# A change to a kernel

A Trainium2 kernel in raw Bass. Each change is traced through the code before it is run; then its result is given, and at the end why.

## The inputs

From the reference program:

~~~python
D_MODEL = 1024
BATCH = 1
SEQ = 256
DEPTH = 2
GRID_W = 64
HEAD_DIM = 64
ATTN_HEADS = 8
ATTN_KV_HEADS = 2
ATTN_WIDTH = ATTN_HEADS * HEAD_DIM
KV_WIDTH = ATTN_KV_HEADS * HEAD_DIM
HY_HEADS = 4
HY_WIDTH = HY_HEADS * HEAD_DIM
HY_ORDER = 2
FN_GROUPS = 4
FN_WIDTH = FN_GROUPS * HEAD_DIM
D_MIX = ATTN_WIDTH + HY_WIDTH + FN_WIDTH
HY_PROJ = (HY_ORDER + 1) * HY_WIDTH
IN_COLS = ATTN_WIDTH + 2 * KV_WIDTH + HY_PROJ + FN_WIDTH
Q_BLOCK = 128
ROPE_THETA = 10000.0
SHORT_CONV = 3
HY_BANDS = 8
HY_POS_FEATS = 1 + 2 * HY_BANDS
HY_FILTER_WIDTH = 64
HY_FILTERS = HY_ORDER * 2 * HY_WIDTH
HY_FAST_DECAY_PCT = 0.3
HY_SLOW_DECAY_PCT = 1.5
HY_DECAY_TARGET = 1e-2
PEER_KEYS = 128
PEER_EXPERTS = PEER_KEYS * PEER_KEYS
PEER_HEADS = 8
PEER_DK = 256
PEER_TOPK = 16
PEER_TOKEN_BLOCK = 128
EPS = 1e-6
kernel_name = 'hybrid_attn_hyena_fnet_peer_encoder'
_drawn_inputs = setup_inputs
def setup_inputs(seed: int = 0) -> dict:
    key = jax.random.key(seed)
    ks = jax.random.split(key, 32)
    def nrm(k, shape, scale):
        return jax.random.normal(k, shape, jnp.float32) * scale
    def gain(k, shape):
        return 1.0 + 0.02 * jax.random.normal(k, shape, jnp.float32)
    return {
        'x': nrm(ks[0], (BATCH, SEQ, D_MODEL), 1.0),
        'norm1_g': gain(ks[1], (DEPTH, D_MODEL)),
        'w_in': nrm(ks[2], (DEPTH, D_MODEL, IN_COLS), D_MODEL ** -0.5),
        'q_norm_g': gain(ks[3], (DEPTH, HEAD_DIM)),
        'k_norm_g': gain(ks[4], (DEPTH, HEAD_DIM)),
        'hy_conv_w': nrm(ks[5], (DEPTH, SHORT_CONV, HY_PROJ), SHORT_CONV ** -0.5),
        'hy_conv_b': nrm(ks[6], (DEPTH, HY_PROJ), 0.02),
        'hy_w1': nrm(ks[7], (DEPTH, HY_POS_FEATS, HY_FILTER_WIDTH), HY_POS_FEATS ** -0.5),
        'hy_b1': nrm(ks[8], (DEPTH, HY_FILTER_WIDTH), 0.02),
        'hy_freq1': gain(ks[9], (DEPTH, HY_FILTER_WIDTH)),
        'hy_w2': nrm(ks[10], (DEPTH, HY_FILTER_WIDTH, HY_FILTER_WIDTH), HY_FILTER_WIDTH ** -0.5),
        'hy_b2': nrm(ks[11], (DEPTH, HY_FILTER_WIDTH), 0.02),
        'hy_freq2': gain(ks[12], (DEPTH, HY_FILTER_WIDTH)),
        'hy_w3': nrm(ks[13], (DEPTH, HY_FILTER_WIDTH, HY_FILTERS), HY_FILTER_WIDTH ** -0.5),
        'hy_bias': nrm(ks[14], (DEPTH, HY_ORDER, HY_WIDTH), 0.1),
        'fn_w': nrm(ks[15], (DEPTH, FN_GROUPS, HEAD_DIM, HEAD_DIM), HEAD_DIM ** -0.5),
        'fn_b': nrm(ks[16], (DEPTH, FN_WIDTH), 0.02),
        'mix_norm_g': gain(ks[17], (DEPTH, D_MIX)),
        'w_out': nrm(ks[18], (DEPTH, D_MIX, D_MODEL), D_MIX ** -0.5),
        'norm2_g': gain(ks[19], (DEPTH, D_MODEL)),
        'peer_w_query': nrm(ks[20], (DEPTH, D_MODEL, PEER_HEADS * PEER_DK), D_MODEL ** -0.5),
        'peer_sub_keys': nrm(ks[21], (DEPTH, 2, PEER_HEADS, PEER_KEYS, PEER_DK // 2), (PEER_DK // 2) ** -0.5),
        'peer_u': nrm(ks[22], (DEPTH, PEER_EXPERTS, D_MODEL), D_MODEL ** -0.5),
        'peer_v': nrm(ks[23], (DEPTH, PEER_EXPERTS, D_MODEL), PEER_HEADS ** -0.5),
        'final_g': gain(ks[24], (D_MODEL,)),
    }
def setup_inputs(seed=0):
    import zlib
    import numpy as np
    out = dict(_drawn_inputs(seed))
    spreads = {}
    factors = {'hy_freq2': 2.676, 'final_g': 2.815}
    for name, (base, spread) in spreads.items():
        noise = np.random.default_rng([zlib.crc32(name.encode()), seed]).standard_normal(out[name].shape)
        drawn = base * np.exp(spread * noise) if base else spread * noise
        out[name] = __import__('jax').numpy.asarray(drawn.astype(out[name].dtype))
    for name, factor in factors.items():
        out[name] = (out[name] * factor).astype(out[name].dtype)
    return out
~~~

## The kernel

This version passes the check below. Parts that the changes do not touch are left out, as marked.

~~~python
from contextlib import ExitStack
import concourse.bass as bass
from concourse import mybir
ALU = mybir.AluOpType
ACT = mybir.ActivationFunctionType
AX = mybir.AxisListType
F32 = mybir.dt.float32
F32R = mybir.dt.float32r
BF16 = mybir.dt.bfloat16
U32 = mybir.dt.uint32
P = 128
DEPTH = 2
SEQ = 256
D = 1024
TB = SEQ // P
DT = D // P
HEAD = 64
HEADS, KV_HEADS = 8, 2
# ... lines 19 to 22 left out
PH, KEYS, TOPK = 8, 128, 16
# ... lines 24 to 35 left out
KC = {"ident": 0, "iota": 128, "ones": 256, "cos": 384, "sin": 512, "neg_half": 640, "not_first": 641, "iota16": 642}
# ... lines 37 to 51 left out
XN = 19712
# ... lines 53 to 60 left out
B0, A0, O0, Q0, U0, V0, TILES = 0, 8, 16, 24, 40, 168, 296
OUT_ORDER = (6, 7, 0, 1, 2, 3, 4, 5)
EARLY = 48
# ... lines 64 to 66 left out
LO_POOL = 2 * (O0 + 8) + 2 * EARLY + 2 * GROUPS
LO_DVE = 2 * TILES - LO_POOL
UNIT_BANKS = (4, 6, 4, 6)
FNET_BANKS, ATTN_BANKS, HYENA_BANKS = ((4, 5), (6, 7)), ((1, 2), (3, 0)), ((4, 5), (6, 7))
# ... lines 71 to 76 left out
        self.sem, self.per_layer = sem, per_layer
def at(signal, layer, count):
    return signal.sem, layer * signal.per_layer + count
def hybrid_encoder(nc, x_in, w_proj, sub_keys, tab_u, tab_v, pvec, pmat, gain_qk, kconst, cfilter,
                   cdft, final_g, out):
    with ExitStack() as ctx:
        def sb(name, shape, dt=F32):
            return ctx.enter_context(nc.sbuf_tensor(name, shape, dt))
        def sig(name, per_layer):
            return Signal(ctx.enter_context(nc.semaphore(name)), per_layer)
        work = sb("work", [P, P, SEQ])
        x = sb("x", [P, TB, D])
        x_hl = sb("x_hl", [P, DT, 2, SEQ], F32R)
        raw = sb("raw", [P, 4, D])
        tab_hi = sb("tab_hi", [P, 2, D], F32R)
        tab_lo = sb("tab_lo", [P, 2, D], F32R)
# ... lines 93 to 101 left out
        dist_abs = sb("dist_abs", [P, 4, P])
        sums = sb("sums", [P, 2, 2, SEQ])
        ps = ctx.enter_context(nc.psum_tensor("ps", [P, 8, 512], F32))
        x_hi, x_lo = x_hl[:, :, 0, :], x_hl[:, :, 1, :]
        workf = work[:, :, :].rearrange("p j t -> p (j t)")
        onef = onehot[:, :, :].rearrange("p s c -> p (s c)")
        w_halves = w_words[:, :, :].bitcast(BF16).rearrange("p t (k e) -> p t k e", e=2)
        rows = [onehot[:, s, 0:8 * P].rearrange("p (t k c) -> p t k c", t=4, k=2) for s in range(2)]
# ... lines 110 to 115 stand in the diff
            return workf[:, start:start + n]
        ident = kc[:, KC["ident"]:KC["ident"] + P]
        iota = kc[:, KC["iota"]:KC["iota"] + P]
        ones = kc[:, KC["ones"]:KC["ones"] + P]
        cos_r = kc[:, KC["cos"]:KC["cos"] + TB * HEAD].rearrange("p (b d) -> p b d", b=TB)
# ... lines 121 to 123 left out
        def par(name, i=0, rows=P):
            return pv[0:rows, PV[name] + i:PV[name] + i + 1]
        ss = small[:, 0:2]
        rinv = small[:, 2:4]
        ss4 = small[:, 60:64]
# ... lines 129 to 160 left out
        xn = area(XN, 2048).rearrange("p (b d) -> p b d", b=TB)
# ... lines 162 to 190 left out
        best = onef[:, 1536:1792].rearrange("p (b h n) -> p b h n", b=TB, h=PH)
# ... lines 192 to 209 left out
        hi_done = sig("hi_done", 2 * TILES)
        lo_pool = sig("lo_pool", LO_POOL)
        lo_dve = sig("lo_dve", LO_DVE)
        half_used = sig("half_used", 2 * TILES)
# ... lines 214 to 226 left out
        f_scaled = sig("f_scaled", 1)
        spec_ready = sig("spec_ready", 4)
        part_done = sig("part_done", 4)
        spec_done = sig("spec_done", 1)
        rope_tab_done = sig("rope_tab_done", 1)
# ... lines 232 to 241 stand in the diff
        qkv_done = sig("qkv_done", TB)
        qk_sq = sig("qk_sq", 4)
        conv_done = sig("conv_done", 3)
        fold_done = sig("fold_done", 2)
        zT_ready = sig("zT_ready", 2)
# ... lines 247 to 279 left out
        out_added = sig("out_added", 12)
# ... lines 281 to 286 left out
        gate_exp = sig("gate_exp", 1)
# ... lines 288 to 315 left out
        def half(buf, n, h, width=512):
            return buf[:, n % buf.shape[1], h * width:(h + 1) * width]
# ... lines 318 to 327 left out
        def _(sp):
# ... lines 329 to 372 left out
            for l in range(DEPTH):
# ... lines 374 to 395 left out
                for n in range(4):
                    slot_free(U0 + n)
                    sp.dma_start(raw[:, n, :], tab_u[l, n, :, :]).then_inc(raw_in[n].sem, 16)
                def load_tile(j, table, signal, offset, s=None):
                    slot = j % 4 if s is None else s
                    sp.wait_ge(*at(signal, l, j * 2 + offset - 6))
                    sp.dma_start(raw[:, slot, :], table[l, j, :, :]).then_inc(raw_in[slot].sem, 16)
# ... lines 403 to 428 left out
            sp.wait_ge(*at(whi_done, DEPTH - 1, (8192 + D) // SEQ))
            sp.wait_ge(*at(wlo_done, DEPTH - 1, (8192 + D) // SEQ))
            sp.dma_start(area(8192, D), final_g[:, :]).then_inc(fg_in.sem, 16)
            for b in range(TB):
                for h in range(2):
                    col = slice(h * 512, (h + 1) * 512)
                    sp.wait_ge(fin.sem, 2 * b + h + 1)
                    sp.dma_start(out[b * P:(b + 1) * P, col], xn[:, b, col]).then_inc(out_written.sem, 16)
# ... lines 437 to 445 left out
        def _(pe):
            mm, tr = nc.tensor.matmul, nc.tensor.transpose
            pe.wait_ge(const_in.sem, 16)
            for l in range(DEPTH):
# ... lines 450 to 452 left out
                def keep_clock(n, bank):
                    for _ in range(n):
                        mm(ps[:, bank, 0:P], ident, ident, start=True, stop=True)
# ... lines 456 to 463 left out
                def filter_taps(m, banks):
                    pe.wait_ge(*at(params_in, m, 16 * PARAM_PIECES))
                    pe.wait_ge(*at(sine_done, m, 2))
                    for n in range(2):
                        for b in range(TB):
                            rows = slice(64 * b, 64 * (b + 1))
                            last = mm(ps[:, banks[b] + n, :], f_h2[rows, b * P:(b + 1) * P],
# ... lines 471 to 473 left out
                def filter_norm(m, bank):
                    pe.wait_ge(*at(filt_total, m, 1))
                    for n in range(4):
                        last = mm(ps[:, bank, n:n + 1], f_total[:, n * P:(n + 1) * P], ones[:, 0:1], start=True, stop=True)
                    last.then_inc(f_norm_ready.sem, 1)
                def filter_spectrum(n, bank):
                    m, src = ((hcos, f_sum), (hsin, f_dif))[n // 2]
                    mm(ps[:, bank, :], m[:, n % 2, :], src[:, n % 2, :, :], start=True, stop=True)\
                        .then_inc(spec_ready.sem, 1)
                def fnet_matrix(m, bank):
                    pe.wait_ge(*at(params_in, m, 16 * PARAM_PIECES))
                    for n, name in enumerate(("bc", "bs")):
                        last = mm(ps[:, bank, n * 256:(n + 1) * 256], fc[:, CF[name]:CF[name] + P],
                                  fm[:, PM["fw"]:PM["fw"] + 256], start=True, stop=True)
                    last.then_inc(fn_m_ready.sem, 1)
                def transpose_x(done, first):
                    for b in range(TB):
                        pe.wait_ge(*at(xn_done, l, done + b + 1))
                        for k in (0, 4, 1, 5, 2, 6, 3, 7):
                            last = tr(ps[:, first + k % 4, (k // 4) * 256 + b * P:(k // 4) * 256 + (b + 1) * P],
# ... lines 494 to 499 stand in the diff
                        for c in range(4 * h, 4 * h + 4):
                            if k == 0 and c in (2, 4):
                                pe.wait_ge(*at(part_done, l, 2 + c // 2))
                            if k == 0 and c == 6:
                                pe.wait_ge(*at(f_mean, l, 1))
                            bank = ps[:, c // 2, (c % 2) * 256:(c % 2) * 256 + 256]
                            col = slice((c % 4) * P, (c % 4 + 1) * P)
                            hi, lo = half(tab_hi, A0 + k, h)[:, col], half(tab_lo, A0 + k, h)[:, col]
                            mm(bank, hi, x_lo[:, k, :], start=(k == 0 and c % 2 == 0), stop=False,
                               skip_group_check=True)
                            mm(bank, hi, x_hi[:, k, :], start=False, stop=False, skip_group_check=True)
                            last = mm(bank, lo, x_hi[:, k, :], start=False, stop=(k == DT - 1), skip_group_check=True)
                        last.then_inc(half_used.sem, 1)
                def qkv(k):
                    pe.wait_ge(*at(h_hi, l, k + 1))
                    if k:
                        pe.wait_ge(*at(h_lo, l, k + 1))
                    for h in range(2):
                        in_halves(B0 + k, h)
                        hi, lo = half(tab_hi, B0 + k, h, 384), half(tab_lo, B0 + k, h, 384)
                        for b in range(TB):
                            tok = slice(b * P, (b + 1) * P)
                            bank = ps[:, 4 + 2 * b + h, 0:384]
                            mm(bank, x_hi[:, k, tok], lo, start=(k == 0), stop=False)
                            mm(bank, x_hi[:, k, tok], hi, start=False, stop=False)
                            if k == 0 and h == 0 and b == 0:
                                pe.wait_ge(*at(h_lo, l, 1))
                            last = mm(bank, x_lo[:, k, tok], hi, start=False, stop=(k == DT - 1))
                        last.then_inc(half_used.sem, 1)
                if l == 0:
# ... lines 530 to 541 left out
                    pe.wait_ge(*at(h_lo, l, DT))
# ... lines 543 to 566 left out
                pe.wait_ge(*at(h_lo, l, DT))
# ... lines 568 to 671 left out
                def output_tile(n, banks, before=None):
                    c, first, final = OUT_ORDER[n], n in (0, 2), n in (1, 5)
                    for h, b in ((h, b) for h in range(2) for b in range(TB)):
# ... lines 675 to 684 left out
                        if b == 1:
                            last.then_inc(half_used.sem, 1)
                def output_last():
                    for b in range(TB):
                        tok = slice(b * P, (b + 1) * P)
                        for n in (6, 7):
                            c = OUT_ORDER[n]
                            for h in range(2):
# ... lines 693 to 701 left out
                                if b == 1:
                                    last.then_inc(half_used.sem, 1)
# ... lines 704 to 741 left out
                for n in range(3, 6):
                    output_tile(n, ATTN_BANKS)
                pe.wait_ge(*at(out_added, l, 4))
                pe.wait_ge(*at(hyena_sq, l, 1))
                group_sums(4, 6, HYENA_SUMS)
# ... lines 747 to 757 stand in the diff
                    for h in range(2):
                        in_halves(Q0 + n, h)
                        for c in range(4):
                            tile = part * 8 + h * 4 + c
                            bank = ps[:, tile // 2, (tile % 2) * 256:(tile % 2) * 256 + 256]
                            col = slice(c * P, (c + 1) * P)
                            hi, lo = half(tab_hi, Q0 + n, h)[:, col], half(tab_lo, Q0 + n, h)[:, col]
                            mm(bank, hi, x_hi[:, k, :], start=(k == 0 and c % 2 == 0), stop=False,
                               skip_group_check=True)
                            mm(bank, lo, x_hi[:, k, :], start=False, stop=False, skip_group_check=True)
                            if n == 0 and h == 0 and c == 0:
                                pe.wait_ge(*at(h_lo, l, DT + 1))
                            last = mm(bank, hi, x_lo[:, k, :], start=False, stop=(k == DT - 1), skip_group_check=True)
                        last.then_inc(half_used.sem, 1)
                pe.wait_ge(*at(subk_in, l, 16))
                pe.wait_ge(*at(query_act, l, 4))
                for part, b in ((0, 0), (0, 1), (1, 0), (1, 1)):
# ... lines 775 to 778 left out
                    for c in range(8 * part, 8 * part + 8):
                        last = mm(ps[:, 4 * b + c // 4, (c % 4) * P:(c % 4 + 1) * P],
# ... lines 781 to 783 left out
                def u_tile(i, s, signal, offset):
                    j = i * 4 + s
                    for h in range(2):
                        pe.wait_ge(*at(signal, l, j * 2 + offset + h + 1))
                        for k in range(4):
                            col = slice(k * P, (k + 1) * P)
# ... lines 790 to 794 left out
                        last.then_inc(half_used.sem, 1)
# ... lines 796 to 800 left out
                def gates(i, s, first):
# ... lines 802 to 806 left out
                    for t in range(4):
                        gate = ps[:, 4 + s % 2, t * P:(t + 1) * P]
                        for n, (word, end) in enumerate(PARTS):
                            last = mm(gate, columns[s % 2][:, t, :], row_halves[s % 2][:, t, word, :, end],
                                      start=(n == 0), stop=(n == 2))
                    last.then_inc(gates_ready.sem, 1)
                def u_gates(i, first=False):
                    for s in range(4):
# ... lines 815 to 817 left out
                        u_tile(i, s, lo_pool, LO_G)
                        if s % 2:
                            gates(i, s - 1, first)
                            gates(i, s, first)
                def u_tail(i):
                    for s in range(4):
# ... lines 824 to 829 stand in the diff
                u_product(EARLY // 4, False, lo_dve, LO_U)
                pe.wait_ge(*at(topk_done, l, 1))
                for n in range(3):
                    for b in range(TB):
                        last = tr(ps[:, 4 + n // 2, (n % 2) * 256 + b * P:(n % 2) * 256 + (b + 1) * P],
                                  chosen[:, n, b, :], ident)
                last.then_inc(picksT_ready.sem, 1)
                u_product(EARLY // 4 + 1, False, lo_dve, LO_U)
                pe.wait_ge(*at(picksT_done, l, 1))
                u_gates(GATE0 // 4, first=True)
                with pe.Fori(GATE0 // 4 + 1, GATE1 // 4) as i:
                    u_gates(i)
                with pe.Fori(GATE1 // 4, 32) as i:
                    u_tail(i)
                def v_product(i, first, final):
                    for s in range(4):
# ... lines 846 to 851 left out
                        for h, b in order:
# ... lines 853 to 862 left out
                            if b == 1:
                                last.then_inc(half_used.sem, 1)
# ... lines 865 to 889 left out
        def _(act):
            fn = nc.scalar.activation
            act.wait_ge(table_kept.sem, 1)
            fn(small[:, 125:126], small[:, 124:125], ACT.Square)
            for l in range(DEPTH):
                def upper(n, h, width=512):
                    if n >= 2:
                        act.wait_ge(*at(half_used, l, 2 * n - 2 if n in (A0, A0 + 1) else 2 * n + h - 3))
                    if h == 0:
                        act.wait_ge(*at(raw_in[n % 4], l, 16 * (n // 4 + 1)))
                    fn(half(tab_hi, n, h, width), half(raw, n, h, width), ACT.Copy).then_inc(hi_done.sem, 1)
                def square_sums():
                    for b in range(TB):
                        act.wait_ge(*at(layer_done, l, b + 1))
                        fn(x_lo[:, b * 4:(b + 1) * 4, :], x[:, b, :].rearrange("p (k t) -> p k t", k=4), ACT.Square,
                           accum_out=ss[:, b:b + 1]).then_inc(sq_sum.sem, 1)
                def transposed_upper(gain, done, first):
                    for k in range(DT):
                        if k < 4:
                            act.wait_ge(*at(xT_ready, l, done // 2 + k + 1))
                        else:
# ... lines 911 to 916 stand in the diff
                    act.wait_ge(*at(spec_ready, l, n + 1))
                    fn(spec_part[:, n, :], ps[:, bank, :], ACT.Copy).then_inc(part_done.sem, 1)
                def first_upper(h):
                    act.wait_ge(*at(half_used, l, h - 3))
                    upper(0, h, 384)
# ... lines 922 to 935 left out
                def sine(m, n):
                    act.wait_ge(*at(sine_arg, m, n + 1))
                    rows = slice(0, (64, P)[n])
                    fn((f_h1, f_h2)[n][rows, :], arg[rows, :], ACT.Sin).then_inc(sine_done.sem, 1)
                def filter_squares(m, b):
                    act.wait_ge(*at(filt_done, m, b + 1))
                    fn(filt_sq[:, b, :, :, :], filt[:, b, :, :, :], ACT.Square).then_inc(filt_sq_done.sem, 1)
# ... lines 943 to 960 left out
                act.wait_ge(*at(half_used, l, 2 * (B0 + DT)))
                for h, b in ((1, 0), (1, 1), (0, 0), (0, 1)):
# ... lines 963 to 965 left out
                    fn(rope[:, start:start + cols], ps[:, 4 + 2 * b + h, 0:cols], ACT.Square).then_inc(qk_sq.sem, 1)
# ... lines 967 to 976 left out
                for b in range(TB):
                    for g in range(KV_HEADS):
                        start = b * 640 + A_W + g * HEAD
                        last = fn(k_twice[:, b, g, :, :], rope[:, start:start + HEAD].rearrange("p (a d) -> p a d", a=1)
                                  .broadcast_to([P, 2, HEAD]), ACT.Copy,
                                  scale=r20[:, 10 * b + HEADS + g:10 * b + HEADS + g + 1])
# ... lines 983 to 985 left out
                for g, dst in ((3, k_t), (0, q_t[:, 0:2, :]), (1, q_t[:, 2:4, :])):
                    act.wait_ge(*at(qkT_ready, l, (2, 3, 0, 1)[g]))
                    fn(dst, ps[:, 4 + g, :].rearrange("p (k t) -> p k t", k=2), ACT.Copy,
                       scale=1.0 if g == 3 else float(HEAD) ** 0.5).then_inc(qkT_done.sem, 1)
                upper(13, 0)
                upper(13, 1)
                def exponentials(u):
                    act.wait_ge(*at(max_done, l, u + 1))
                    for s in range(4):
                        head = 10 * (u // 2) + 2 * s + u % 2
                        last = fn(probs[u][:, s, :],
                                  ps[:, UNIT_BANKS[u] + s // 2, (s % 2) * 256:(s % 2) * 256 + 256], ACT.Exp,
                                  bias=nmx[:, 4 * u + s:4 * u + s + 1], scale=r20[:, head:head + 1],
                                  accum_out=rs[:, 4 * u + s:4 * u + s + 1])
# ... lines 1000 to 1007 left out
                act.wait_ge(*at(half_used, l, 2 * (A0 + DT)))
                def channels_taken(g):
                    if g == 3:
                        fn(fn_u, ps[:, 3, :].rearrange("p (k t) -> p k t", k=2), ACT.Copy).then_inc(chan_done.sem, 1)
                    else:
                        fn(p_t[:, 2 * g:2 * g + 2, 1:257], ps[:, g, :].rearrange("p (k t) -> p k t", k=2),
                           ACT.Copy).then_inc(chan_done.sem, 1)
                def z_transposed(o):
                    act.wait_ge(*at(zT_ready, l, o + 1))
                    fn(z_t, ps[:, 0, :].rearrange("p (b c) -> p b c", b=TB), ACT.Copy).then_inc(zT_done.sem, 1)
# ... lines 1018 to 1024 left out
                def probs_transposed(u):
                    act.wait_ge(*at(pT_ready, l, u + 1))
                    fn(probs_t[:, u, 0, :, :], ps[:, UNIT_BANKS[u], :].rearrange("p (s q) -> p s q", q=P),
                       ACT.Copy).then_inc(pT_act.sem, 1)
                def attention_out(b):
                    act.wait_ge(*at(attn_ready, l, 2 * b + 2))
                    fn(mixed_sq[:, 0:4, b * P:(b + 1) * P], ps[:, 3, :].rearrange("p (k q) -> p k q", k=4),
                       ACT.Square).then_inc(attn_sq.sem, 1)
                    for k in range(4):
                        last = fn(x_hi[:, k, b * P:(b + 1) * P], ps[:, 3, k * P:(k + 1) * P], ACT.Copy,
                                  scale=par("gm", k))
# ... lines 1036 to 1045 left out
                for b in range(TB):
                    act.wait_ge(*at(fn1_ready, l, b + 1))
                    fn(fn_p[:, b, :, :, :], ps[:, 3 - b, :].rearrange("p (q m c) -> p q m c", q=2, m=2),
                       ACT.Copy).then_inc(fn1_done.sem, 1)
# ... lines 1050 to 1057 left out
                for q in range(2):
                    last = fn(fn_u[:, q, :], ps[:, 4, q * 256:(q + 1) * 256], ACT.Identity, bias=par("fb", q))
                last.then_inc(fn2_done.sem, 1)
                act.wait_ge(*at(fn2_done, l, 1))
                for q in range(2):
                    last = fn(x_hi[:, 6 + q, :], fn_u[:, q, :], ACT.Copy, scale=par("gm", 6 + q))
                last.then_inc(mix_hi.sem, 1)
                fn(mixed_sq[:, 6:8, :], fn_u, ACT.Square).then_inc(fnet_sq.sem, 1)
# ... lines 1066 to 1071 left out
                fn(mixed_sq[:, 4:6, :], conv[:, 0:2, :], ACT.Square).then_inc(hyena_sq.sem, 1)
                for q in range(2):
                    last = fn(x_hi[:, 4 + q, :], conv[:, q, :], ACT.Copy, scale=par("gm", 4 + q))
                last.then_inc(mix_hi.sem, 1)
                output_upper(4)
                for n in range(5, 8):
# ... lines 1078 to 1092 stand in the diff
                    fn(query_t[:, 2 * g:2 * g + 2, :], ps[:, g, :].rearrange("p (k t) -> p k t", k=2),
                       ACT.Copy).then_inc(query_act.sem, 1)
# ... lines 1095 to 1102 stand in the diff
                       ACT.Copy).then_inc(scores_act.sem, 1)
                def u_upper(i, s):
                    for h in range(2):
                        act.wait_ge(*at(half_used, l, i * 8 + 2 * (U0 + s) + h - 3))
                        if h == 0:
                            act.wait_ge(*at(raw_in[s], l, i * 16 + 16 * (U0 // 4 + 1)))
                        fn(half(tab_hi, s, h), half(raw, s, h), ACT.Copy).then_inc(hi_done.sem, 1)
                def keep_part(n, bank, first=False):
                    act.wait_ge(*at(half_used, l, n * 4 + 2 * U0 + 4))
                    if not first:
                        act.wait_ge(*at(gelu_done, l, n - 1))
                    fn(sums[:, bank // 2, :, :], ps[:, bank:bank + 2, 256:512], ACT.Copy).then_inc(part_kept.sem, 1)
                def gelu(n, bank):
                    act.wait_ge(*at(summed, l, n + 1))
                    fn(work[:, bass.ds(2 * n, 2), :], sums[:, bank // 2, :, :], ACT.Gelu).then_inc(gelu_done.sem, 1)
# ... lines 1118 to 1124 left out
                    keep_part(i * 2, 0)
                    gelu(i * 2 - 1, 2)
                u_upper(0, 2)
                u_upper(0, 3)
                keep_part(0, 0, True)
                u_quad(1, True)
# ... lines 1131 to 1138 stand in the diff
                def gelu_of_sums(n, bank):
                    act.wait_ge(*at(summed, l, n + 1))
                    fn(ps[:, bank:bank + 2, 0:256], sums[:, bank // 2, :, :], ACT.Gelu).then_inc(gelu_done.sem, 1)
                def distances(i, s, first):
                    q = i * 2 + s // 2 - GATE0 // 2
                    if not (first and s == 0):
                        act.wait_ge(*at(hot_i_act, l, q))
                    for t in range(4):
                        last = fn(dist_abs[:, t, :], iota, ACT.Abs,
                                  bias=minus_i[:, bass.ds(i * 16 + 4 * s + t - 4 * GATE0, 1)])
                    last.then_inc(abs_done.sem, 1)
                def one_hot_i(i, s, first):
# ... lines 1151 to 1153 left out
                    fn(columns[0], dist_abs[:, :, :], ACT.Relu, scale=-1.0, bias=1.0).then_inc(hot_i_act.sem, 1)
# ... lines 1155 to 1194 left out
                def weight_upper(i, s):
                    fn(w_hi[:, s % 2, :], work[:, i * 4 + s, :], ACT.Copy).then_inc(whi_done.sem, 1)
                def v_quad(i, first=False):
                    for s in range(4):
                        for h in range(2):
                            act.wait_ge(*at(half_used, l, i * 8 + 2 * (V0 + s) + h - 3))
# ... lines 1201 to 1204 left out
                            fn(half(tab_hi, s, h), half(raw, s, h), ACT.Copy).then_inc(hi_done.sem, 1)
# ... lines 1206 to 1229 left out
            for n in range(2 * TB):
                act.wait_ge(last_added.sem, n + 1)
                fn(x_lo[:, 2 * n:2 * n + 2, :], x[:, n // 2, (n % 2) * 512:(n % 2 + 1) * 512]
                   .rearrange("p (k t) -> p k t", k=2), ACT.Square, scale=D ** -0.5,
                   accum_out=ss20[:, n:n + 1]).then_inc(last_sq.sem, 1)
        @block.gpsimd
        def _(pool):
            tt = nc.gpsimd.tensor_tensor
            pool.wait_ge(const_in.sem, 16)
            for l in range(DEPTH):
                def inverse_root(n, dst, src, width):
                    pool.wait_ge(*at(mean_sq, l, n))
                    tt(dst, src, neg_half.broadcast_to([P, width]), ALU.pow).then_inc(inv_root.sem, 1)
                def lower(n, h, width=512):
                    if n >= 2:
                        pool.wait_ge(*at(half_used, l, 2 * n - 2 if n in (A0, A0 + 1) else 2 * n + h - 3))
                    pool.wait_ge(*at(hi_done, l, 2 * n + h + 1))
                    tt(half(tab_lo, n, h, width), half(raw, n, h, width), half(tab_hi, n, h, width).bitcast(F32),
                       ALU.subtract).then_inc(lo_pool.sem, 1)
# ... lines 1249 to 1253 left out
                if l:
                    pool.wait_ge(*at(xn_done, l, TB))
# ... lines 1256 to 1275 left out
                def filter_root(m):
                    pool.wait_ge(*at(f_mean, m, 1))
                    tt(f_r, f_ms, neg_half.broadcast_to([P, 4]), ALU.pow).then_inc(f_root_done.sem, 1)
                if l == 0:
                    pool.wait_ge(*at(sumdif_done, l, 4))
                for n in range(A0, A0 + DT):
# ... lines 1282 to 1289 left out
                for n in range(O0 + 2, Q0):
                    if n == O0 + 4:
                        inverse_root(3, r6[:, 0:2], ms6[:, 0:2], 2)
                    lower(n, 0)
                    lower(n, 1)
# ... lines 1295 to 1313 stand in the diff
                nc.gpsimd.memset(area(GATE0 * SEQ, UNIT_A - GATE0 * SEQ), 1.0).then_inc(unit_set.sem, 1)
                with pool.Fori(GATE0 // 4, GATE1 // 4) as i:
                    u_lower(i)
                if l + 1 < DEPTH:
                    pool.wait_ge(*at(gqk_in, l + 1, 16))
# ... lines 1319 to 1325 left out
            for b in range(TB):
                pool.wait_ge(last_mean.sem, b + 1)
                tt(rinv[:, b:b + 1], ms[:, b:b + 1], neg_half, ALU.pow).then_inc(last_root.sem, 1)
        @block.vector
        def _(dve):
# ... lines 1331 to 1338 left out
            for l in range(DEPTH):
# ... lines 1340 to 1343 left out
                def norm_scale():
                    dve.wait_ge(*at(sq_sum, l, 2))
                    v.tensor_scalar(ms, ss, 1.0 / D, EPS, ALU.mult, ALU.add).then_inc(mean_sq.sem, 1)
                    dve.wait_ge(*at(inv_root, l, 1))
                    for b in range(TB):
                        v.tensor_scalar(xn[:, b, :], x[:, b, :], rinv[:, b:b + 1], None, ALU.mult)\
                            .then_inc(xn_done.sem, 1)
                def transposed_lower(gain, done, bank, first=0, end=DT):
                    for k in range(first, end):
                        dve.wait_ge(*at(h_hi, l, done + k + 1))
                        v.scalar_tensor_tensor(x_lo[:, k, :], ps[:, bank + k % 4, (k // 4) * 256:(k // 4) * 256 + 256],
                                               par(gain, k), x_hi[:, k, :].bitcast(F32), ALU.mult, ALU.subtract)\
                            .then_inc(h_lo.sem, 1)
                def sine_taken(m, n, bank):
                    rows = (64, P)[n]
                    dve.wait_ge(*at(mlp_ready, m, n + 1))
                    v.tensor_scalar(arg[0:rows, :], ps[0:rows, bank, 0:256], par(("b1", "b2")[n], rows=rows),
                                    par(("f1", "f2")[n], rows=rows), ALU.add, ALU.mult).then_inc(mlp_taken.sem, 1)
# ... lines 1362 to 1385 left out
                def filter_total(m):
                    dve.wait_ge(*at(filt_sq_done, m, TB))
                    link(v.tensor_tensor(filt_sq[:, 0, :, :, :], filt_sq[:, 0, :, :, :], filt_sq[:, 1, :, :, :], ALU.add))
                    v.tensor_tensor(f_total.rearrange("p (o c) -> p o c", o=2), filt_sq[:, 0, :, 0, :],
                                    filt_sq[:, 0, :, 1, :], ALU.add).then_inc(filt_total.sem, 1)
                def filter_mean(m, bank):
                    dve.wait_ge(*at(f_norm_ready, m, 1))
                    v.tensor_scalar(f_ms, ps[:, bank, 0:4], EPS, None, ALU.add).then_inc(f_mean.sem, 1)
                def filter_scale(m):
# ... lines 1395 to 1399 left out
                    v.tensor_tensor(hb, hb, f_n, ALU.mult).then_inc(f_scaled.sem, 1)
# ... lines 1401 to 1453 left out
                def hyena_fold(o):
# ... lines 1455 to 1457 left out
                    v.tensor_tensor(folded[:, 1, :, :], ahead, back, ALU.subtract).then_inc(fold_done.sem, 1)
# ... lines 1459 to 1496 left out
                def softmax_scale(u):
# ... lines 1498 to 1500 left out
                    v.tensor_tensor(probs[u], probs[u],
                                    rrs[:, 4 * u:4 * u + 4].rearrange("p (s a) -> p s a", a=1)
                                    .broadcast_to([P, 4, 256]), ALU.mult).then_inc(probs_done.sem, 1)
# ... lines 1504 to 1516 left out
                def lower(n, h):
                    dve.wait_ge(*at(half_used, l, 2 * n + h - 3))
                    dve.wait_ge(*at(hi_done, l, 2 * n + h + 1))
                    v.tensor_tensor(half(tab_lo, n, h), half(raw, n, h), half(tab_hi, n, h).bitcast(F32),
                                    ALU.subtract).then_inc(lo_dve.sem, 1)
                def group_mean(n, g, width, bank):
                    dve.wait_ge(*at(group_ready, l, n))
                    v.tensor_scalar(ms6[:, 2 * g:2 * g + 2], ps[:, bank, 0:2], 1.0 / width, EPS, ALU.mult,
                                    ALU.add).then_inc(mean_sq.sem, 1)
                def add_group(n, g, banks, blocks=(0, 1), halves=(0, 1)):
                    if n < 2:
                        dve.wait_ge(*at(half_used, l, 2 * (O0 + (2, 6)[n])))
                    elif blocks[0] == 0:
                        dve.wait_ge(*at(out_first, l, 1))
                    dve.wait_ge(*at(inv_root, l, 2 + n))
                    if n:
                        dve.wait_ge(*at(out_added, l, 4 * n))
                    for b in blocks:
                        for h in halves:
                            if n == 2 and b == 1:
                                dve.wait_ge(*at(half_used, l, 2 * Q0 - 1 + h))
                            v.scalar_tensor_tensor(x[:, b, h * 512:(h + 1) * 512], ps[:, banks[b][h], :],
                                                   r6[:, 2 * g + b:2 * g + b + 1], x[:, b, h * 512:(h + 1) * 512],
                                                   ALU.mult, ALU.add).then_inc(out_added.sem, 1)
# ... lines 1541 to 1565 left out
                dve.wait_ge(*at(half_used, l, 2 * (B0 + DT)))
# ... lines 1567 to 1572 left out
                for b in range(TB):
                    v.tensor_reduce(ss20[:, 10 * b:10 * b + 10], rope3[:, b, :].rearrange("p (n d) -> p n d", d=HEAD),
                                    AX.X, ALU.add).then_inc(qk_mean.sem, 1)
# ... lines 1576 to 1598 left out
                mixed_lower(2, [(6 + q, slice(0, SEQ), fn_u[:, q, :]) for q in range(2)])
# ... lines 1600 to 1606 left out
                add_group(0, 2, FNET_BANKS)
                hyena_gate(1)
                mixed_lower(4, [(4 + q, slice(0, SEQ), conv[:, q, :]) for q in range(2)])
                add_group(1, 0, ATTN_BANKS)
                group_mean(3, 1, HY_W, HYENA_SUMS)
                def block_mean(b):
# ... lines 1613 to 1642 stand in the diff
                        dve.wait_ge(*at(scores_act, l, 4))
                    v.tensor_copy(scores[:, 0, 4 * g:4 * g + 4, :], ps[:, g, :].rearrange("p (k n) -> p k n", k=4))\
                        .then_inc(scores_dve.sem, 1)
                settled(dve)
                def sum_pair(n, bank):
                    dve.wait_ge(*at(part_kept, l, n + 1))
                    both = sums[:, bank // 2, :, :]
                    v.tensor_tensor(both, ps[:, bank:bank + 2, 0:256], both, ALU.add).then_inc(summed.sem, 1)
# ... lines 1651 to 1684 left out
                v.tensor_tensor(bests, bests, ssg.rearrange("p (n a) -> p n a", a=1).broadcast_to([P, 16, 16]),
                                ALU.subtract).then_inc(best_done.sem, 1)
# ... lines 1687 to 1704 left out
                dve.wait_ge(*at(gate_exp, l, 1))
# ... lines 1706 to 1710 left out
                def u_lower_half(i, s, h):
                    dve.wait_ge(*at(half_used, l, i * 8 + 2 * (U0 + s) + h - 3))
                    dve.wait_ge(*at(hi_done, l, i * 8 + 2 * (U0 + s) + h + 1))
                    v.tensor_tensor(half(tab_lo, s, h), half(raw, s, h), half(tab_hi, s, h).bitcast(F32),
                                    ALU.subtract).then_inc(lo_dve.sem, 1)
# ... lines 1716 to 1735 left out
                v.tensor_tensor(w_halves[:, :, 1, 1], rest, w_halves[:, :, 0, 0], ALU.subtract).then_inc(picksT_done.sem, 1)
# ... lines 1737 to 1756 left out
                def gate_pair(n, bank, groups):
# ... lines 1758 to 1760 left out
                    v.tensor_tensor(pair, ps[:, bank:bank + 2, 0:256], pair, ALU.mult).then_inc(gated.sem, 1)
# ... lines 1762 to 1803 left out
                def v_lower(i, s, h):
                    dve.wait_ge(*at(half_used, l, i * 8 + 2 * (V0 + s) + h - 3))
                    dve.wait_ge(*at(hi_done, l, i * 8 + 2 * (V0 + s) + h + 1))
                    v.tensor_tensor(half(tab_lo, s, h), half(raw, s, h), half(tab_hi, s, h).bitcast(F32),
                                    ALU.subtract).then_inc(lo_dve.sem, 1)
# ... lines 1809 to 1875 left out
            for b in range(TB):
                for h in range(2):
                    col = slice(h * 512, (h + 1) * 512)
# ... lines 1879 to 1885 left out
            def last_scale(b, h):
                col = slice(h * 512, (h + 1) * 512)
# ... lines 1888 to 1898 left out
def constants():
# ... lines 1900 to 1906 left out
    col = np.tile(np.arange(64), SEQ // 64).astype(f32)
# ... lines 1908 to 1997 left out
~~~

## The check

Each version is built for the chip and then run in the instruction-level simulator with its race detector on. The run must end, and the outputs must be finite and agree with the reference within bounds. A version can fail by a data race, a semaphore race, a deadlock, NaN or inf, wrong values, a read of memory that it has not written, or a refusal by the build. The simulator fills memory that was never written with NaN and refuses most reads of bytes that still belong to an earlier tile.

## Change 1, to the kernel above

~~~diff
--- before.py
+++ after.py
@@ -110,6 +110,12 @@
         row_halves = [onehot[:, s, 0:8 * P].bitcast(BF16).rearrange("p (t k c e) -> p t k c e", t=4, k=2, e=2)
                       for s in range(2)]
         columns = [onehot[:, s, 8 * P:10 * P].bitcast(BF16).rearrange("p (t c) -> p t c", t=4) for s in range(2)]
+        diag = dist_abs[:, 0:TB, :]
+        def row_tile(k):
+            col = (k // 2 % 2) * 256
+            return ps[:, 4 + k % 2 + 2 * (k // 4), col:col + 256]
+        token_scale = sums[:, 0, 0, :]
+        scaled = [sums[:, 1, n, :] for n in range(2)]
         picksf = picks[:, :, :].rearrange("p n t -> p (n t)")
         chosenf = chosen[:, :, :, :].rearrange("p n b t -> p (n b t)")
         def area(start, n):
@@ -232,10 +238,17 @@
         sq_sum = sig("sq_sum", 6)
         mean_sq = sig("mean_sq", 6)
         inv_root = sig("inv_root", 6)
-        xn_done = sig("xn_done", 2 * TB)
+        xn_done = sig("xn_done", TB)
         xT_ready = sig("xT_ready", 8)
         h_hi = sig("h_hi", 16)
         h_lo = sig("h_lo", 16)
+        diag_ready = sig("diag_ready", TB)
+        scale_ready = sig("scale_ready", 1)
+        scale_taken = sig("scale_taken", 1)
+        row_sum = sig("row_sum", DT)
+        row_scaled = sig("row_scaled", DT)
+        scaled_hi = sig("scaled_hi", DT)
+        scaled_lo = sig("scaled_lo", DT)
         fn_m_ready = sig("fn_m_ready", 1)
         fn_m_done = sig("fn_m_done", 1)
         chan_done = sig("chan_done", 4)
@@ -494,6 +507,12 @@
                                       xn[:, b, k * P:(k + 1) * P], ident)
                             if b == 1 and k >= 4:
                                 last.then_inc(xT_ready.sem, 1)
+                def transpose_rows(k0):
+                    for b in range(TB):
+                        pe.wait_ge(*at(out_added, l, 12 if k0 else 10 + b))
+                        for k in range(k0, k0 + 4):
+                            last = tr(row_tile(k)[:, b * P:(b + 1) * P], x[:, b, k * P:(k + 1) * P], ident)
+                    last.then_inc(xT_ready.sem, 2)
                 def channels(k):
                     for h in range(2):
                         in_halves(A0 + k, h)
@@ -747,11 +766,20 @@
                 pe.wait_ge(*at(mix_lo, l, 4))
                 output_last()
                 pe.wait_ge(*at(out_added, l, 8))
-                keep_clock(14, 1)
-                transpose_x(2, 4)
+                transpose_rows(0)
                 keep_clock(3, 1)
                 for n in range(16):
                     part, k = n // 8, n % 8
+                    if n == 1:
+                        transpose_rows(4)
+                    if n == 6:
+                        pe.wait_ge(*at(h_lo, l, 2 * DT))
+                        pe.wait_ge(*at(diag_ready, l, TB))
+                        for b in range(TB):
+                            last = mm(ps[:, 7, b * P:(b + 1) * P], ones, diag[:, b, :], start=True, stop=True)
+                        last.then_inc(scale_ready.sem, 1)
+                    if n == 8:
+                        pe.wait_ge(*at(scale_taken, l, 1))
                     pe.wait_ge(*at(h_hi, l, DT + k + 1))
                     if n:
                         pe.wait_ge(*at(h_lo, l, DT + (DT if part else k + 1)))
@@ -824,6 +852,7 @@
                         if s % 2 == 0:
                             pe.wait_ge(*at(gated, l, i * 2 + s // 2 - 1 - GATE0 // 2))
                         u_tile(i, s, lo_dve, LO_T)
+                pe.wait_ge(*at(scaled_lo, l, DT))
                 u_product(0, True, lo_pool, LO_E)
                 with pe.Fori(1, EARLY // 4) as i:
                     u_product(i, False, lo_pool, LO_E)
@@ -911,6 +940,16 @@
                             act.wait_ge(*at(h_lo, l, done + k - 3))
                         fn(x_hi[:, k, :], ps[:, first + k % 4, (k // 4) * 256:(k // 4) * 256 + 256], ACT.Copy,
                            scale=par(gain, k)).then_inc(h_hi.sem, 1)
+                def rows_upper(start, end):
+                    for k in range(start, end):
+                        if k % 4 < 2:
+                            act.wait_ge(*at(xT_ready, l, 6 + 2 * (k // 4)))
+                        else:
+                            act.wait_ge(*at(h_lo, l, DT + k - 1))
+                        fn(x_hi[:, k, :], row_tile(k), ACT.Copy, scale=par("g2", k)).then_inc(h_hi.sem, 1)
+                def scaled_upper(k):
+                    act.wait_ge(*at(row_scaled, l, k + 1))
+                    fn(x_hi[:, k, :], scaled[k % 2], ACT.Copy).then_inc(scaled_hi.sem, 1)
                 def spectrum_part(n, bank):
                     act.wait_ge(*at(filt_sq_done, l, TB))
                     act.wait_ge(*at(sumdif_done, l, 4))
@@ -1078,15 +1117,22 @@
                     output_upper(n)
                 upper(Q0, 0)
                 upper(Q0, 1)
-                for n in range(2 * TB):
-                    act.wait_ge(*at(out_added, l, 8 + n + 1))
-                    col = slice((n % 2) * 512, (n % 2 + 1) * 512)
-                    fn(xn[:, n // 2, col], x[:, n // 2, col], ACT.Square, scale=D ** -0.5,
-                       accum_out=ss4[:, n:n + 1]).then_inc(sq_sum.sem, 1)
+                def block_squares(b):
+                    for n in range(2 * b, 2 * b + 2):
+                        act.wait_ge(*at(out_added, l, 8 + n + 1))
+                        col = slice((n % 2) * 512, (n % 2 + 1) * 512)
+                        fn(xn[:, n // 2, col], x[:, n // 2, col], ACT.Square, scale=D ** -0.5,
+                           accum_out=ss4[:, n:n + 1]).then_inc(sq_sum.sem, 1)
+                block_squares(0)
+                rows_upper(0, 2)
                 upper(Q0 + 1, 0)
                 upper(Q0 + 1, 1)
-                transposed_upper("g2", 8, 4)
+                rows_upper(2, DT)
+                block_squares(1)
                 for n in range(Q0 + 2, Q0 + 10):
+                    if n == Q0 + 8:
+                        act.wait_ge(*at(scale_ready, l, 1))
+                        fn(token_scale, ps[:, 7, 0:256], ACT.Copy).then_inc(scale_taken.sem, 1)
                     upper(n, 0)
                     upper(n, 1)
                 for g in range(4):
@@ -1095,8 +1141,12 @@
                 for n in range(Q0 + 10, U0 + 1):
                     upper(n, 0)
                     upper(n, 1)
+                    if n > Q0 + 10:
+                        scaled_upper(n - Q0 - 11)
                 upper(U0 + 1, 0)
+                scaled_upper(DT - 2)
                 upper(U0 + 1, 1)
+                scaled_upper(DT - 1)
                 for g in range(4):
                     act.wait_ge(*at(scores_ready, l, (3, 4, 7, 8)[g]))
                     fn(scores[:, 1, 4 * g:4 * g + 4, :], ps[:, 4 + g, :].rearrange("p (k n) -> p k n", k=4),
@@ -1131,8 +1181,9 @@
                 with act.Fori(2, 9) as i:
                     u_quad(i)
                 act.wait_ge(*at(best_done, l, 1))
-                fn(best.rearrange("p b h n -> p (b h n)"), best.rearrange("p b h n -> p (b h n)"),
-                   ACT.Exp).then_inc(gate_exp.sem, 1)
+                for b in range(TB):
+                    last = fn(best[:, b, :, :], best[:, b, :, :], ACT.Exp, scale=rinv[:, b:b + 1])
+                last.then_inc(gate_exp.sem, 1)
                 u_quad(9)
                 with act.Fori(10, GATE0 // 4) as i:
                     u_quad(i)
@@ -1295,19 +1346,37 @@
                 inverse_root(4, r6[:, 2:4], ms6[:, 2:4], 2)
                 for b in range(TB):
                     inverse_root(5 + b, rinv[:, b:b + 1], ms[:, b:b + 1], 1)
-                def u_lower(i):
-                    for s in range(4):
+                def u_lower_half(i, s, h):
+                    pool.wait_ge(*at(half_used, l, i * 8 + 2 * (U0 + s) + h - 3))
+                    pool.wait_ge(*at(hi_done, l, i * 8 + 2 * (U0 + s) + h + 1))
+                    tt(half(tab_lo, s, h), half(raw, s, h), half(tab_hi, s, h).bitcast(F32),
+                       ALU.subtract).then_inc(lo_pool.sem, 1)
+                def u_lower(i, first=0):
+                    for s in range(first, 4):
                         for h in range(2):
-                            pool.wait_ge(*at(half_used, l, i * 8 + 2 * (U0 + s) + h - 3))
-                            pool.wait_ge(*at(hi_done, l, i * 8 + 2 * (U0 + s) + h + 1))
-                            tt(half(tab_lo, s, h), half(raw, s, h), half(tab_hi, s, h).bitcast(F32),
-                               ALU.subtract).then_inc(lo_pool.sem, 1)
+                            u_lower_half(i, s, h)
                 def set_ones(start, end):
                     tt(area(start, P), ones, ones, ALU.mult)
                     return nc.gpsimd.memset(area(start + P, end - start - P), 1.0)
+                def scale_rows(k):
+                    pool.wait_ge(*at(half_used, l, 2 * (Q0 + 8 + k) + 2))
+                    if k >= 2:
+                        pool.wait_ge(*at(scaled_lo, l, k - 1))
+                    tt(scaled[k % 2], x_hi[:, k, :].bitcast(F32), x_lo[:, k, :].bitcast(F32), ALU.add)\
+                        .then_inc(row_sum.sem, 1)
+                    pool.wait_ge(*at(row_sum, l, k + 1))
+                    tt(scaled[k % 2], scaled[k % 2], token_scale, ALU.mult).then_inc(row_scaled.sem, 1)
                 pool.wait_ge(*at(xT_ready, l, 8))
                 set_ones(UNIT_A, CAND).then_inc(unit_set.sem, 1)
-                with pool.Fori(0, EARLY // 4) as i:
+                pool.wait_ge(*at(scale_taken, l, 1))
+                for k in range(DT - 2):
+                    scale_rows(k)
+                u_lower_half(0, 0, 0)
+                scale_rows(DT - 2)
+                u_lower_half(0, 0, 1)
+                scale_rows(DT - 1)
+                u_lower(0, 1)
+                with pool.Fori(1, EARLY // 4) as i:
                     u_lower(i)
                 pool.wait_ge(*at(topk_done, l, 1))
                 set_ones(CAND, P * SEQ).then_inc(unit_set.sem, 1)
@@ -1613,30 +1682,44 @@
                     dve.wait_ge(*at(sq_sum, l, 2 + 2 * b + 2))
                     v.scalar_tensor_tensor(ms[:, b:b + 1], ss4[:, 2 * b:2 * b + 1], EPS, ss4[:, 2 * b + 1:2 * b + 2],
                                            ALU.add, ALU.add).then_inc(mean_sq.sem, 1)
-                def block_scale(b):
-                    dve.wait_ge(*at(out_added, l, 8 + 2 * b + 2))
+                def rows_lower(start, end):
+                    for k in range(start, end):
+                        dve.wait_ge(*at(h_hi, l, DT + k + 1))
+                        v.scalar_tensor_tensor(x_lo[:, k, :], row_tile(k), par("g2", k), x_hi[:, k, :].bitcast(F32), ALU.mult,
+                                               ALU.subtract).then_inc(h_lo.sem, 1)
+                def scale_diagonal(b):
                     dve.wait_ge(*at(inv_root, l, 5 + b))
-                    v.tensor_scalar(xn[:, b, :], x[:, b, :], rinv[:, b:b + 1], None, ALU.mult).then_inc(xn_done.sem, 1)
+                    v.tensor_scalar(diag[:, b, :], ident, rinv[:, b:b + 1], None, ALU.mult).then_inc(diag_ready.sem, 1)
+                def scaled_lower(k):
+                    dve.wait_ge(*at(scaled_hi, l, k + 1))
+                    v.tensor_tensor(x_lo[:, k, :], scaled[k % 2], x_hi[:, k, :].bitcast(F32), ALU.subtract)\
+                        .then_inc(scaled_lo.sem, 1)
                 add_group(2, 1, HYENA_BANKS, (0,))
                 lower(Q0, 0)
                 lower(Q0, 1)
-                add_group(2, 1, HYENA_BANKS, (1,), (0,))
-                block_mean(0)
-                add_group(2, 1, HYENA_BANKS, (1,), (1,))
-                block_scale(0)
-                block_mean(1)
-                block_scale(1)
-                transposed_lower("g2", 8, 4, 0, 2)
+                add_group(2, 1, HYENA_BANKS, (1,))
+                rows_lower(0, 2)
                 lower(Q0 + 1, 0)
                 lower(Q0 + 1, 1)
-                transposed_lower("g2", 8, 4, 2, DT)
+                rows_lower(2, DT)
                 for n in range(Q0 + 2, U0):
                     lower(n, 0)
                     lower(n, 1)
+                    if n == Q0 + 3:
+                        block_mean(0)
+                        block_mean(1)
+                    if n == Q0 + 4:
+                        scale_diagonal(0)
+                        scale_diagonal(1)
+                    if n >= Q0 + 11:
+                        scaled_lower(n - Q0 - 11)
+                scaled_lower(DT - 3)
                 dve.wait_ge(*at(half_used, l, 2 * U0))
                 for g in range(4):
                     v.tensor_copy(query_t[:, 8 + 2 * g:10 + 2 * g, :],
                                   ps[:, 4 + g, :].rearrange("p (k t) -> p k t", k=2)).then_inc(query_dve.sem, 1)
+                scaled_lower(DT - 2)
+                scaled_lower(DT - 1)
                 for g in range(4):
                     dve.wait_ge(*at(scores_ready, l, (1, 2, 5, 6)[g]))
                     if g == 3:
~~~

### Trace

1. The diff, in order.
 - Views: `diag` on `dist_abs[:, 0:2]`, `row_tile` on PSUM banks 4 to 7, `token_scale` on `sums[:, 0, 0]`, `scaled` on `sums[:, 1, 0/1]`.
 - Signals: `xn_done` drops to 2 per layer; seven signals are new.
 - PE: `transpose_rows` on raw x, a broadcast matmul at n == 6, a `scale_taken` wait at n == 8, a `scaled_lo` wait before `u_product(0, ...)`.
 - ACT: `rows_upper`, `scaled_upper`, `block_squares` split, `token_scale` copy, Exp with `scale=rinv`.
 - Pool: `scale_rows` placed around `u_lower`.
 - DVE: `rows_lower`, `scale_diagonal`, `scaled_lower`; `block_scale` goes.

2. Meaning. Before, query input was g2·x·rinv. Now the queries use g2·x, so each token's scores are larger by the positive factor 1/rinv. Order within a token is unchanged, and `bests - ssg` carries the same factor. The Exp with `scale=rinv[:, b:b+1]` restores it; `best` is `p b h n` with the token on the partition. The u products use the rescaled x. The left-out top-k lines could hold an absolute constant; nothing printed shows one.

3. `xn_done`: `norm_scale` increments twice. `transpose_x` with done 0 waits for 1 and 2, and Pool waits `at(xn_done, l, TB)`. With 2 per layer these are exact. The printed `transpose_x(2, 4)` and `block_scale` leave together.

4. `xT_ready`: the first transposition gives 4, then `last.then_inc(xT_ready.sem, 2)` twice gives 6 and 8. `rows_upper` waits 6 for k=0,1 and 8 for k=4,5; Pool waits 8. One engine makes all increments. The Trainium skill's overview says compute semaphores increment by 1, while DMA ones need 16. Whether 2 on a matmul is refused is not settled by any printed line; this stays a small risk.

5. Do the transposes overwrite live PSUM? `HYENA_BANKS` is (4,5),(6,7). `transpose_rows(0)` writes k=0..3: bank 4 col 0, bank 5 col 0, bank 4 col 256, bank 5 col 256. For b=0 it waits `out_added` 10, when both b=0 adds have read banks 4 and 5. For b=1 it waits 11 and reads x columns 0:512, written by exactly that add. DVE may then be reading bank 7, a different bank. `transpose_rows(4)` waits 12 and uses banks 6 and 7. Both are closed.

6. ACT against DVE on one bank. ACT k=2 (bank 4) waits `h_lo` DT+1, so DVE k=0 is done; k=3 waits DT+2; k=6 waits DT+5; k=7 waits DT+6. DVE k starts after `h_hi` DT+k+1, and ACT k+1 is in the neighbouring bank. At k=4, ACT is on bank 6 while DVE is on 4 or 5. There is no collision. PE meanwhile writes banks 0 to 3 (tiles 0..7 at n < 8), and writes 6 and 7 only before count 8.

7. `x_hi` is overwritten after `xT_ready` 6, which follows `output_last` on PE, and matmuls complete in order. The mixing operands are dead by then.

8. Is there a deadlock at the start? PE n=0 needs `h_hi` DT+1, the Q0 halves, and `h_lo` DT+1. ACT does `block_squares(0)` (counts 9, 10), `rows_upper(0, 2)`, `upper(Q0+1)`; DVE does `rows_lower(0, 2)`, then `lower(Q0+1)`. PE then runs `transpose_rows(4)` before n=1's waits, which frees ACT at k=4. All of it advances.

9. `block_squares(1)` is now late and scribbles on `xn[:, 1]`, while Pool's `set_ones(UNIT_A, CAND)` waits only `xT_ready` 8, which can come before those squares. Can the memset race with ACT's scratch write? UNIT_A and CAND are left out. Pool's program has `inverse_root(5 + b, ...)` before `set_ones`, however; b=1 waits `mean_sq` 6, whose DVE instruction waits `sq_sum` 6, the last square. The memset is therefore after the squares wherever the area lies. PE no longer reads `xn` here.

10. Scale broadcast. DVE writes `diag[:, b]` after `inv_root` 5 and 6; those follow `block_mean`, after `lower(Q0+3)`. `scale_diagonal` follows `lower(Q0+4)`, which needs `half_used` up to 2Q0+6, that is three tiles. PE at n=6 has six tiles done, so `diag_ready` can arrive. The matmul gives the sum over k of 1·diag[k, t] = rinv[t] in every partition. Bank 7 is free since `h_lo` 2·DT was awaited. ACT copies it at n = Q0+8, having needed half 2Q0+12 for Q0+7, which PE finishes before its n == 6 block. PE n=8 waits `scale_taken` before reusing bank 7. The fp32 operands and shapes [P,128] and [P,256] fit.

11. `scale_rows(k)`. It waits `half_used` 2(Q0+8+k)+2, both halves of the last tile that reads row k: k=0 gives 2Q0+18, k=7 gives 2·U0. `row_sum` orders the in-place multiply. For k ≥ 2 it waits `scaled_lo` k-1, the DVE read of row k-2; that DVE read itself waited `scaled_hi`, so both readers have left the buffer. All Pool operands are in SBUF.

12. Cycle test of the rescale. ACT at n=Q0+11 does `upper(n)`, then row 0, which needs tile Q0+8; the upper already needed tile Q0+9. At n=Q0+14, row 3 needs tile Q0+11 and `scaled_lo` 2, and DVE gives the latter at its n=Q0+12. At n=U0, row 5 needs `scaled_lo` 4 from DVE n=Q0+14. Each DVE `lower(n)` stands before its `scaled_lower`, so PE is fed.
 Tail: Pool does row 5, then `u_lower_half(0, 0, 0)` with `hi_done` 2U0+1, issued by ACT before its row 5. Row 6 needs `scaled_lo` 5, made by DVE at n=Q0+15. Row 7 needs 6, made by `scaled_lower(DT - 3)` ahead of DVE's `half_used` wait. DVE rows 6 and 7 need only ACT's copies, which precede ACT's score reads. There is no cycle.

13. `u_lower` counts: two halves for s=0, six for s=1..3, then `Fori(1, 12)`; `lo_pool` keeps its order and total. `half(raw, 0, h)` matches U0=40, slot 0 of raw and slot 0 of the table buffers.

14. `sums` reuse: `keep_part(0, 0, True)` waits `half_used` 2U0+4, which follows PE's `scaled_lo` DT, hence the last read of `token_scale` and `scaled`. That same wait gives `u_product(0, ...)` complete `x_hi` and `x_lo`, since every `scaled_lower` awaited its `scaled_hi`. `dist_abs` is rewritten by ACT only after `scale_ready`.

15. `rinv` for Exp: Pool wrote it, DVE awaited `inv_root` 5 and 6, and ACT awaits `best_done` from DVE. The next layer's write comes long after. Recomputing x as hi plus lo loses only the residual rounding already accepted by the split.

16. Weighing. No certain fault is found. The riskiest new access is the late `xn` scratch write against Pool's memset, closed by `pool.wait_ge(*at(mean_sq, l, n))` in `inverse_root(6, ...)`. What remains is the increment of 2 and the left-out users of `sums`, `xn` and the top-k constants. The forecast is a pass.

Verdict before the run: it passes the check (chance of passing: 82 in 100).

### Result

The version passed the check. It also gave the right result on a Trainium2 chip.

## Why change 1 passed

A near version failed with a data race:

~~~text
PsumBankConflict: PSUM bank conflict (core 0): DVE READ(ps) and the earlier Activation READ(ps) both use PSUM bank 4, partitions 0-31, and nothing orders them: the earlier instruction is Activation instruction #141 and engine DVE is only synchronized with Activation instructions through #140.
Prior Instruction I-6302 : ACT Activation wait:S[xT_ready]>=5 out=[dt.float32r@x_hl_set+512:[[4096, 128], [1, 256]]] in=[dt.float32@ps_set+2304:[[4096, 128], [1, 256]], 0, dt.float32@pv_set+9:[[58, 128], [1, 1]], 0] func=ActivationFunctionType.Copy  update:S[h_hi]++1
[cut]
~~~

From that version to this one (the hunks that bear on the fault; 2 others are left out):

~~~diff
--- before.py
+++ after.py
@@ -112,4 +112,7 @@
         columns = [onehot[:, s, 8 * P:10 * P].bitcast(BF16).rearrange("p (t c) -> p t c", t=4) for s in range(2)]
         diag = dist_abs[:, 0:TB, :]
+        def row_tile(k):
+            col = (k // 2 % 2) * 256
+            return ps[:, 4 + k % 2 + 2 * (k // 4), col:col + 256]
         token_scale = sums[:, 0, 0, :]
         scaled = [sums[:, 1, n, :] for n in range(2)]
@@ -509,8 +512,6 @@
                         pe.wait_ge(*at(out_added, l, 12 if k0 else 10 + b))
                         for k in range(k0, k0 + 4):
-                            last = tr(ps[:, 4 + k // 2, (k % 2) * 256 + b * P:(k % 2) * 256 + (b + 1) * P],
-                                      x[:, b, k * P:(k + 1) * P], ident)
-                            if b == 1 and k % 2:
-                                last.then_inc(xT_ready.sem, 1)
+                            last = tr(row_tile(k)[:, b * P:(b + 1) * P], x[:, b, k * P:(k + 1) * P], ident)
+                    last.then_inc(xT_ready.sem, 2)
                 def channels(k):
                     for h in range(2):
@@ -942,7 +943,9 @@
                 def rows_upper(start, end):
                     for k in range(start, end):
-                        act.wait_ge(*at(xT_ready, l, 4 + k // 2 + 1))
-                        fn(x_hi[:, k, :], ps[:, 4 + k // 2, (k % 2) * 256:(k % 2) * 256 + 256], ACT.Copy,
-                           scale=par("g2", k)).then_inc(h_hi.sem, 1)
+                        if k % 4 < 2:
+                            act.wait_ge(*at(xT_ready, l, 6 + 2 * (k // 4)))
+                        else:
+                            act.wait_ge(*at(h_lo, l, DT + k - 1))
+                        fn(x_hi[:, k, :], row_tile(k), ACT.Copy, scale=par("g2", k)).then_inc(h_hi.sem, 1)
                 def scaled_upper(k):
                     act.wait_ge(*at(row_scaled, l, k + 1))
@@ -1683,7 +1686,6 @@
                     for k in range(start, end):
                         dve.wait_ge(*at(h_hi, l, DT + k + 1))
-                        v.scalar_tensor_tensor(x_lo[:, k, :], ps[:, 4 + k // 2, (k % 2) * 256:(k % 2) * 256 + 256],
-                                               par("g2", k), x_hi[:, k, :].bitcast(F32), ALU.mult, ALU.subtract)\
-                            .then_inc(h_lo.sem, 1)
+                        v.scalar_tensor_tensor(x_lo[:, k, :], row_tile(k), par("g2", k), x_hi[:, k, :].bitcast(F32), ALU.mult,
+                                               ALU.subtract).then_inc(h_lo.sem, 1)
                 def scale_diagonal(b):
                     dve.wait_ge(*at(inv_root, l, 5 + b))
~~~

The place most easily broken is ACT and DVE reading the same transposed rows in PSUM, one row apart. `row_tile` puts k=0 in bank 4 and k=1 in bank 5, so DVE, released by `h_hi` DT+1, reads bank 4 while ACT reads bank 5. ACT returns to bank 4 at k=2 only after `act.wait_ge(*at(h_lo, l, DT + k - 1))`, here DT+1, which is DVE's k=0. For k=4 and 5 the banks are 6 and 7, and k=6 and 7 wait for DT+5 and DT+6.

The near version used `4 + k // 2`, so k=0 and k=1 shared bank 4. The message names ACT instruction #141 reading `ps_set+2304`, which is 4·512+256 and so k=1, with `wait:S[xT_ready]>=5` and no `h_lo` wait. DVE was synchronized only through #140, likely ACT's k=0 copy, so the DVE read was likely k=0 in `rows_lower`. The message does not print that instruction.

The rule is stated by the message and by the Trainium skill's PSUM page: two engines on one bank and quadrant must be ordered, reads against reads included. On the chip that page has ScalarE read with VectorE read raising `PSUM_COLLISION`. The near version on a chip: not run.

The trace in hindsight. The forecast was right. Step 6 decided it: it set ACT's waits DT+1, DT+2, DT+5 and DT+6 against the banks that DVE reads. Step 16 ranked the `xn` scratch write as riskiest, whereas the near run broke on the bank pairing.

The values in step 10 (2Q0+6, 2Q0+12) and step 11 (2Q0+18, 2·U0) hold.

The pass settles step 4's doubt for the build, simulator and this chip run: `last.then_inc(xT_ready.sem, 2)` was accepted. Step 2 rested on left-out top-k lines; the correct values leave no sign of an absolute constant there. Step 9 did not need the left-out values of UNIT_A and CAND, because `inverse_root` with b=1 orders the memset either way.

To carry over. When a change lets ScalarE and VectorE each read rows of a PSUM tensor one row apart, list the bank of each row and check that the row one engine reads next never shares a bank and quadrant with the row the other may still be reading, unless a wait orders them. Disjoint columns and read-only access do not help.
